# A change to a kernel

A Trainium2 kernel in raw Bass. Each change is traced through the code before it is run; then its result is given, and at the end why.

## The inputs

From the reference program:

~~~python
D_MODEL = 1024
BATCH = 1
SEQ = 512
DEPTH = 2
MLA_HEADS = 8
MLA_Q_LORA = 256
MLA_KV_LORA = 128
MLA_NOPE = 64
MLA_ROPE = 32
MLA_V = 64
SWA_HEADS = 8
SWA_KV_HEADS = 2
SWA_HEAD_DIM = 64
SWA_WINDOW = 128
SB_HEADS = 8
SB_HEAD_DIM = 64
D_FF = 4 * D_MODEL
BLOCK = 128
ROPE_THETA = 10000.0
EPS = 1e-6
N_BRANCHES = 3
MIX_A = MLA_HEADS * MLA_V
MIX_B = SWA_HEADS * SWA_HEAD_DIM
MIX_C = SB_HEADS * SB_HEAD_DIM
SPLIT_SIZES = (
    MLA_Q_LORA, MLA_KV_LORA, MLA_ROPE,
    SWA_HEADS * SWA_HEAD_DIM, SWA_KV_HEADS * SWA_HEAD_DIM, SWA_KV_HEADS * SWA_HEAD_DIM,
    SB_HEADS * SB_HEAD_DIM, SB_HEADS * SB_HEAD_DIM, SB_HEADS * SB_HEAD_DIM,
    N_BRANCHES * D_MODEL,
)
IN_WIDTH = sum(SPLIT_SIZES)
SPLIT_POINTS = [int(v) for v in np.cumsum(SPLIT_SIZES)[:-1]]
kernel_name = "hybrid_mla_swa_sinks_stickbreak_gated"
_drawn_inputs = setup_inputs
def setup_inputs(seed: int = 0) -> dict:
    key = jax.random.key(seed)
    ks = jax.random.split(key, 24)
    f32 = jnp.float32
    def dense(k, fan_in, fan_out):
        return jax.random.normal(k, (DEPTH, fan_in, fan_out), f32) * fan_in ** -0.5
    def gain(k, n):
        return 1.0 + 0.05 * jax.random.normal(k, (DEPTH, n), f32)
    x = jax.random.normal(ks[0], (BATCH, SEQ, D_MODEL), f32)
    start = jax.random.randint(ks[1], (BATCH, 1), 0, 1024, dtype=jnp.int32)
    positions = start + jnp.arange(SEQ, dtype=jnp.int32)[None, :]
    return {
        "x": x,
        "positions": positions,
        "g_mix_pre": gain(ks[2], D_MODEL),
        "w_in": dense(ks[3], D_MODEL, IN_WIDTH),
        "b_gate": 0.02 * jax.random.normal(ks[4], (DEPTH, N_BRANCHES * D_MODEL), f32),
        "g_q_lat": gain(ks[5], MLA_Q_LORA),
        "g_kv_lat": gain(ks[6], MLA_KV_LORA),
        "w_uq": dense(ks[7], MLA_Q_LORA, MLA_HEADS * (MLA_NOPE + MLA_ROPE)),
        "w_ukv": dense(ks[8], MLA_KV_LORA, MLA_HEADS * (MLA_NOPE + MLA_V)),
        "swa_sinks": 0.5 * jax.random.normal(ks[9], (DEPTH, SWA_HEADS), f32),
        "w_o_mla": dense(ks[10], MIX_A, D_MODEL),
        "w_o_swa": dense(ks[11], MIX_B, D_MODEL),
        "w_o_sb": dense(ks[12], MIX_C, D_MODEL),
        "w_out": dense(ks[13], D_MODEL, D_MODEL),
        "g_mix_post": gain(ks[14], D_MODEL),
        "g_mlp_pre": gain(ks[15], D_MODEL),
        "w_up": dense(ks[16], D_MODEL, D_FF),
        "w_down": dense(ks[17], D_FF, D_MODEL),
        "g_mlp_post": gain(ks[18], D_MODEL),
    }
def setup_inputs(seed=0):
    import zlib
    import numpy as np
    out = dict(_drawn_inputs(seed))
    spreads = {}
    factors = {'b_gate': 7.508, 'g_q_lat': 5.988, 'g_kv_lat': 3.084, 'swa_sinks': 7.632}
    for name, (base, spread) in spreads.items():
        noise = np.random.default_rng([zlib.crc32(name.encode()), seed]).standard_normal(out[name].shape)
        drawn = base * np.exp(spread * noise) if base else spread * noise
        out[name] = __import__('jax').numpy.asarray(drawn.astype(out[name].dtype))
    for name, factor in factors.items():
        out[name] = (out[name] * factor).astype(out[name].dtype)
    return out
~~~

## The kernel

This version passes the check below. Parts that the changes do not touch are left out, as marked.

~~~python
from contextlib import ExitStack
import concourse.bass as bass
import numpy as np
from concourse import mybir
ALU = mybir.AluOpType
ACT = mybir.ActivationFunctionType
F32 = mybir.dt.float32
F32R = mybir.dt.float32r
I32 = mybir.dt.int32
P = 128
DEPTH, D, SEQ = 2, 1024, 512
HEADS, HEAD = 8, 64
# ... lines 13 to 126 left out
def trunk(nc, A_x, A_pos, A_w, A_vec, A_const, A_trig, A_first, out):
    x_spill = nc.dram_tensor("x_spill", (P, KT, SEQ), F32).ap()
    now = [0]
    with ExitStack() as ctx:
# ... lines 131 to 278 left out
        c_sum = signal("latent_summed", 3)
        squared = signal("squared", 2 * SQUARES + KT)
        summed = signal("summed", 2 * (SQUARES - 2) + KT)
        sum_all = signal("sum_all", 8)
        rs_guess = signal("rs_guess", 16)
        rs_square = signal("rs_square", 8)
        rs_step = signal("rs_step", 16)
        hf_set = signal("latent_scaled", 3)
        lat_h = signal("latent_hi_ready", 3)
        lat_l = signal("latent_lo_ready", 3)
        hhi = signal("h_hi_ready", 32)
        hlo = signal("h_lo_ready", 32)
        scaled_y = signal("scaled_y", 16)
        res = signal("residual", 16)
        rsq_set = signal("rsq_set", 1)
        y_rsq = signal("y_rsq", 8)
        kr_part = signal("kr_part", 1)
        kr_sum = signal("kr_sum", 1)
        kr_hi = signal("kr_hi", 2)
        kr_lo = signal("kr_lo", 2)
        mq_f = signal("mla_q_f", 8)
        mq_h = signal("mla_q_hi", 8)
        mq_l = signal("mla_q_lo", 8)
        mk_h = signal("mla_k_hi", 8)
        mk_l = signal("mla_k_lo", 4)
        mv_h = signal("mla_v_hi", 4)
        mv_l = signal("mla_v_lo", 4)
        mk_free = signal("first_key_out", 1)
        mv_ones = signal("mla_v_ones", 2)
        trig_r = signal("trig_scaled", 2)
        rp_h = signal("rope_in_hi", 5)
        rp_l = signal("rope_in_lo", 5)
        rot = signal("rotated", 5)
        rot_used = signal("rot_used", 5)
        rp_sum = signal("rope_sum", 5)
        rpo_h = signal("rope_out_hi", 5)
        rpo_l = signal("rope_out_lo", 5)
        wv_h = signal("swa_v_hi", 1)
        wv_ones = signal("swa_v_ones", 2)
        sbh = signal("sb_in_hi", 12)
        sbl = signal("sb_in_lo", 8)
        score_full = signal("score_full", 60)
        shared_half = signal("shared_half", 4)
        shift = signal("score_shifted", 40)
        mx_step = signal("max_step", 64)
        mx_all = signal("max_all", 16)
        p_exp = signal("p_exp", 40)
        p_h = signal("p_hi_ready", 24)
        p_l = signal("p_lo_ready", 24)
        pv_full = signal("pv_full", 24)
        pv_free = signal("pv_free", 24)
        sink_e = signal("sink_exp", 8)
        den = signal("denominator", 8)
        den_inv = signal("den_inv", 32)
        o_h = signal("o_hi_ready", 8)
        o_l = signal("o_lo_ready", 8)
        z_min = signal("z_min", 24)
        z_exp = signal("z_exp", 8)
        z_ln = signal("z_ln", 8)
        z_max = signal("z_max", 24)
        z_mask = signal("z_mask", 32)
        sp_h = signal("sp_hi_ready", 8)
        sp_l = signal("sp_lo_ready", 8)
        later_sum = signal("later_sum", 24)
        later_h = signal("later_hi_ready", 8)
        later_l = signal("later_lo_ready", 8)
        tail_full = signal("tail_full", 24)
        a_exp = signal("a_exp", 24)
        sbo_part = signal("sb_o_part", 8)
        sbo = signal("sb_o_set", 8)
        sbo_h = signal("sb_o_hi", 4)
        sbo_l = signal("sb_o_lo", 4)
        mix_add = signal("mix_add", 16)
        mix_gate = signal("mix_gate", 8)
        gate_set = signal("gate_set", 8)
        gate_c = signal("gate_c", 8)
        gate_step = signal("gate_step", 16)
        bias_less = sem("bias_negated")
        mix_h = signal("mix_hi_ready", 8)
        mix_l = signal("mix_lo_ready", 8)
        u_h = signal("u_hi_ready", 32)
        u_s = signal("u_squared", 32)
        u_l = signal("u_lo_ready", 32)
        def banks_of(n):
            return 3 * n if n < HEADS else 2 * n + HEADS
        def chunk_of(name):
            return C[name] if name in C else C[name[:-1]]
        def tiles_of(*name):
            return [(t, 0, (*name, t)) for t in range(HALF)] \
                + [(t, h, (*name, t, h)) for h in range(2) for t in range(HALF, KT)]
        def cols_of(t, h):
            return HALVES[h] if t >= HALF else ALL
        def square_of(j, t, h):
            return (t, ALL) if j == MPRE else (t + h * (KT - HALF), cols_of(t, h))
        def gathered(j, e):
            return 0 if e == 0 else e + 1 if e < KT - 1 or j == MPRE else e
        def sum_bank(h):
            return pv_bank if h else norm_bank
        def slot(name):
            if name in SIDE:
                return 2, 2 * now[0] + SIDE.index(name)
            if name in LAST_HALF:
                return 3, 2 * now[0] + LAST_HALF.index(name)
            g = now[0] * len(G) + G[name]
            return g % 2, g // 2
        def tile_bank(name):
            return (proj + [side_bank, bank[4]])[slot(name)[0]]
        def k_bank(h):
            return tile_bank(("mla_k", h)) if h else bank[4]
        def k_freed(h):
            return freed(("mla_k", h)) if h else mk_free(1)
        def v_bank(j):
            return (bank[5], bank[7], pv_bank, tile_bank(("mla_v", NB - 1)))[j]
        def freed(name):
            b, n = slot(name)
            return (free + [side_free.sem, half_free.sem])[b], n + 1
        def free_of(name):
            return freed(name)[0]
        def chunk_at(c):
            return RING_AT[now[0] * CHUNKS + c] % RING
        def chunk_in(gc, ring_buffer, side_buffer):
            if gc in RING_AT:
                return ring_buffer[:, RING_AT[gc] % RING, :]
            return side_buffer[:, SIDE_CHUNKS.index(gc) % 2, :]
        def landed(gc):
            if gc in RING_AT:
                n = RING_AT[gc]
                return loaded[n % RING], 16 * (n // RING + (n % RING == 3))
            n = SIDE_CHUNKS.index(gc)
            return side_loaded[n % 2], 16 * (n // 2 + 1)
        def first(buffer, i):
            a, b = FIRST[i]
            return buffer[:, 0:3, :].rearrange("p s k -> p (s k)")[:, 3 * P * a:3 * P * b]
        def vt_at(p):
            return vt[1][:, :] if p else cf[:, 0, :]
        def gated_at(b, t):
            return gate2[:, t, :] if b == 2 and t < 4 else gate[:, t % 2, :]
        def stick_in_hi(p, i):
            return sb0_hi[:, i, :] if p == 0 and i < 2 else sb_hi[p % 2][:, i, :]
        def stick_in_lo(p, i):
            return sb0_lo[:, i, :] if p == 0 and i < 2 else sb_lo[p % 2][:, i, :]
        with nc.Block() as block:
            @block.sync
            def _(sp):
                sp.dma_start(vec_all[:, :], A_vec).then_inc(vec_loaded, 16)
                for t in range(KT):
                    sp.dma_start(x[:, t, :], A_x[:, t, :]).then_inc(x_loaded[t], 16)
                for gc in FETCHED:
                    c = gc % CHUNKS
                    if gc == RING:
                        sp.dma_start(cst_f[:, :], A_const).then_inc(const_loaded, 16)
                    if gc in SIDE_CHUNKS:
                        now[0] = gc // CHUNKS - (c < C["up", 0, 0])
                        sp.wait_ge(*full(T[("o", 2, KT - 1) if c >= C["up", 0, 0] else ("down", GROUPS - 2, KT - 1)] + 1))
                    elif gc >= RING:
                        gone = IN_RING[RING_AT[gc] - RING]
                        now[0] = gone // CHUNKS
                        sp.wait_ge(*full(LAST[gone % CHUNKS] + 1))
                    now[0] = gc // CHUNKS
                    if c in OUT_CHUNKS:
                        t = OUT_CHUNKS.index(c)
                        if t == 0:
                            sp.wait_ge(*full(T["o", 1, KT - 1] + 1))
                            if now[0]:
                                sp.wait_ge(spilled, 16 * KT * now[0])
                        sp.dma_start(x[:, t, :], (x_spill if now[0] else A_x)[:, t, :]).then_inc(x_loaded[t], 16)
# ... lines 445 to 847 left out
            def _(act):
# ... lines 849 to 954 left out
                def stick_in(p, i):
                    name = ("stick", p, i)
                    if i < 2:
                        act.wait_ge(*freed(name))
                        src = tmp[:, :]
                    else:
                        tile_ready(name)
                        act.activation(sb_v[p % 2][:, :, :, 0:HEAD],
                                       tile_bank(name)[:, :].rearrange("p (j r d) -> p j r d", j=NB, r=2), ACT.Copy)\
                           .then_inc(sbh.sem, 1)
                        return
                    act.activation(stick_in_hi(p, i), src, ACT.Copy).then_inc(sbh.sem, 1)
# ... lines 967 to 1080 left out
                for now[0] in range(DEPTH):
# ... lines 1082 to 1111 left out
                    mla_q(1)
                    for j in range(NB - 1):
                        mla_v(j)
                    soft_exp(0)
                    split(C["gate", 0, 2] + 2)
                    soft_hi(0, s_f[:, :], p_hi[:, :])
                    act.wait_ge(bias_less, DEPTH)
                    for h in range(HEADS):
                        if h + 2 < HEADS:
                            mla_q(h + 2)
                        if h == HEADS - 2:
                            rope(0, ("swa_k",), 1.0)
                        if h == HEADS - 1:
                            rope_out(0, wk_hi[:, :])
                            rope(1, ("swa_q", 0), 0.125)
                        soft_out(h)
                        if h + 3 < HEADS:
                            split(C["gate", 0, h + 3] + 2)
                        elif h == HEADS - 3:
                            split(C["swa_k",] + 2)
                        elif h == HEADS - 2:
                            split(C["swa_vt",] + 2)
                        else:
                            split(C["swa_q", 0] + 2)
                        if h + 1 < HEADS:
                            soft_exp(h + 1)
                            soft_hi(h + 1, s_f[:, :], p_hi[:, :])
                        if h % 2:
                            out_hi(h)
                        if h < HEADS - 1:
                            gate_soft(h)
                        if h == HEADS - 4 and now[0] == 0:
                            table_sin(3, SIN, 1, slice(0, P))
                            table_sin(4, COS, 0, slice(0, P))
                            act.preload_act_table_set(LN_EXP)
                    tile_ready(("swa_v",))
                    act.activation(wv_hi[:, :, :, 0:HEAD],
                                   tile_bank(("swa_v",))[:, :].rearrange("p (j v d) -> p j v d", j=NB, v=2),
                                   ACT.Copy).then_inc(wv_h.sem, 1)
                    rope_out(1, wq_hi[:, 0, :])
                    split(C["swa_q", 1] + 2)
                    gate_soft(HEADS - 1)
                    rope(2, ("swa_q", 1), 0.125)
                    rope_out(2, wq_hi[:, 1, :])
                    split(C["swa_q", 2] + 2)
                    for t in range(PAIRS):
                        n = 2 * t
                        if t == 0:
                            rope(3, ("swa_q", 2), 0.125)
                        else:
                            soft_out(HEADS + n - 1)
                        soft_exp(HEADS + n)
                        band_hi(n)
                        if t:
                            out_hi(HEADS + n - 1)
                        split(C["o", 0, t] + 2)
                        split(C[(("swa_q", 3), ("stick", 0, 0), ("stick", 0, 1), ("stick_vt", 0))[t]] + 2)
                        soft_exp(HEADS + n + 1)
                        sink_exp(n)
                        if t < 2:
                            rope_out(t + 3, wq_hi[:, t + 2, :])
                        if t == 0:
                            rope(4, ("swa_q", 3), 0.125)
                        elif t < 3:
                            stick_in(0, t - 1)
                        band_hi(n + 1)
                        soft_out(HEADS + n)
                        sink_exp(n + 1)
                    for p in range(PAIRS):
                        h, more = 2 * p, p + 1 < PAIRS
                        stick_exp(h)
                        stick_ln(h)
                        stick_exp(h + 1)
                        stick_ln(h + 1)
                        if p:
                            stick_part(h - 1)
                        if more:
                            split(C["stick", p + 1, 0] + 2)
                            if p == 0:
                                soft_out(2 * HEADS - 1)
# ... lines 1192 to 1199 stand in the diff
                        if more:
# ... lines 1201 to 1206 stand in the diff
                        stick_hi(h + 1)
                        stick_probs(h)
                        stick_probs_hi(h)
                        split((C["stick_vt", p + 1] if more else C["gate", 2, 2]) + 2)
                        stick_probs(h + 1)
                        stick_part(h)
                        stick_probs_hi(h + 1)
                        split(C["gate", 1, 2 * p] + 2)
                        if more:
                            stick_in(p + 1, 2)
                        else:
                            split(C["gate", 2, 3] + 2)
                        split(C["gate", 1, 2 * p + 1] + 2)
                        split(C["o", 1, p] + 2)
                        for t in (2 * p, 2 * p + 1):
                            gate_sigmoid(1, t, gated_at(1, t)).then_inc(gate_set.sem, 1)
                        if not more:
                            stick_part(h + 1)
                            for t in range(4):
                                gate_sigmoid(2, t, gated_at(2, t)).then_inc(gate_c.sem, 1)
                                if t == 0:
                                    stick_out(p)
                        act.preload_act_table_set(LN_EXP)
                    split(C["o", 2, 0] + 2)
                    mix_high(0)
                    mix_high(1)
                    split(C["o", 2, 1] + 2)
                    for t in range(4, KT):
                        split(C["gate", 2, t] + 2)
                        gate_sigmoid(2, t, gated_at(2, t)).then_inc(gate_c.sem, 1)
                        if t % 2:
                            split(C["o", 2, t // 2] + 2)
                            mix_high(t - 3)
                            mix_high(t - 2)
                    mix_high(KT - 2)
                    mix_high(KT - 1)
                    act.preload_act_table_set(LN_EXP)
                    for t in range(KT):
                        if t < HALF:
                            split(C["out", t] + 2)
                        if t == HALF - 1:
                            split(C["out", KT - 1])
                        out_part(t, 0)
                        if t == HALF - 1:
                            split(C["up", 0, 0])
                        elif t == HALF:
                            split(C["up", 0, 1])
                        elif t == HALF + 1:
                            split(C["up", 0, 2])
                    norm_guess(POST)
                    out_part(HALF, 1)
                    for t in range(KT):
                        act.wait_ge(*res(t // 2 + 1))
                        next_in(t, vec(V_MPRE + t), HALF_A)
                        if t == 0:
                            out_part(HALF + 1, 1)
                        elif t == 3:
                            out_part(HALF + 2, 1)
                        elif t == 5:
                            norm_guess(POST, 1)
                    for t in range(KT):
                        act.wait_ge(*res(KT // 2 + t // 2 + 1))
                        next_in(t, vec(V_MPRE + t), HALF_B)
                        if t == 3:
                            split(C["up", 0, 3])
                    up(0)
                    for g in range(GROUPS - 1):
                        up(g + 1)
                        down(g)
                    for t in range(KT):
                        if t < HALF:
                            split(C["down", GROUPS - 1, t] + 2)
                        if t == HALF - 1:
                            split(C["down", GROUPS - 1, KT - 1])
                        down_part(t, 0)
                        if t == HALF - 1:
                            split(CHUNKS + 0)
                        elif t == HALF:
                            split(CHUNKS + 1)
                        elif t == HALF + 2:
# ... lines 1287 to 1311 left out
            def _(dve):
# ... lines 1313 to 1449 left out
                def out_lo(n):
                    m = n // 2
                    b, q = m // PAIRS, m % PAIRS
                    dve.wait_ge(*o_h(m + 1))
                    dve.tensor_tensor(o_lo[b][:, q, :], of[:, :], o_hi[b][:, q, :].bitcast(F32), ALU.subtract)\
                       .then_inc(o_l.sem, 1)
                def mla_q(h):
                    name = ("mla_q", h)
                    tile_ready(name)
                    if h:
                        dve.wait_ge(*mq_l(h))
                    dve.tensor_tensor(mqf[:, :], tile_bank(name)[:, :], QPE, ALU.mult).then_inc(mq_f.sem, 1)
                    dve.wait_ge(*mq_f(h + 1))
                    dve.sem_inc(free_of(name), 1)
                def mla_qk(h):
                    dve.wait_ge(*mq_h(h + 1))
                    dve.tensor_tensor(mq_lo[:, h % 2, :], mqf[:, :], mq_hi[:, h % 2, :].bitcast(F32), ALU.subtract)\
                       .then_inc(mq_l.sem, 1)
                    if h % 2 == 0:
                        keys = k_bank(h)
                        dve.wait_ge(*mk_h(h + 1))
                        dve.tensor_tensor(mk_lo[0:HEAD, 0, :], keys[0:HEAD, :], mk_hi[0:HEAD, 0, :].bitcast(F32),
                                          ALU.subtract).then_inc(mk_l.sem, 1)
                        dve.wait_ge(*mk_h(h + 2))
                        dve.tensor_tensor(mk_lo[0:HEAD, 1, :], keys[HEAD:P, :], mk_hi[0:HEAD, 1, :].bitcast(F32),
                                          ALU.subtract).then_inc(k_freed(h)[0], 1)
                    split(C["mla", h] + 2)
                def mla_v(j):
                    dve.wait_ge(*mv_h((j + 1) % NB + 1))
                    ins = dve.tensor_tensor(mv_lo[:, j, :, 0:3:2, :],
                                            v_bank(j)[:, :].rearrange("p (q r d) -> p q r d", q=PAIRS, r=2),
                                            mv_hi[:, j, :, 0:3:2, :].bitcast(F32), ALU.subtract)
                    ins.then_inc(mv_l.sem, 1)
                    if j == NB - 1:
                        dve.wait_ge(*mv_l(1))
                        dve.sem_inc(free_of(("mla_v", j)), 1)
                def mla_biggest(h):
                    biggest(h, CAUSAL, score, mx)
                def rope_in(n, name, scale):
                    dve.wait_ge(*rp_h(n + 1))
                    if n:
                        dve.wait_ge(*rot(n))
                    if scale == 1.0:
                        dve.tensor_tensor(rp_lo[:, :], tile_bank(name)[:, :], rp_hi[:, :].bitcast(F32), ALU.subtract)\
                           .then_inc(rp_l.sem, 1)
                    else:
                        dve.scalar_tensor_tensor(out=rp_lo[:, :], in0=tile_bank(name)[:, :], scalar=scale,
                                                 in1=rp_hi[:, :].bitcast(F32), op0=ALU.mult, op1=ALU.subtract)\
                           .then_inc(rp_l.sem, 1)
                    if n:
                        dve.wait_ge(*rpo_l(n))
                    dve.scalar_tensor_tensor(out=ra[:, :], in0=tile_bank(name)[:, :], scalar=scale, in1=cos_r,
                                             op0=ALU.mult, op1=ALU.mult).then_inc(free_of(name), 1)
                def rope_turn(n, name, dst, hi):
                    dve.wait_ge(*rot(n + 1))
                    if n:
                        dve.wait_ge(*rp_sum(n))
                    dve.tensor_tensor(rb[:, :], rot_bank[:, :], sin_r, ALU.mult).then_inc(rot_used.sem, 1)
                    dve.wait_ge(*rot_used(n + 1))
                    dve.wait_ge(*freed(name))
                    dve.tensor_tensor(ra[:, :], ra[:, :], rb[:, :], ALU.add).then_inc(rp_sum.sem, 1)
                    dve.wait_ge(*rpo_h(n + 1))
                    dve.tensor_tensor(dst, ra[:, :], hi.bitcast(F32), ALU.subtract).then_inc(rpo_l.sem, 1)
                def band_biggest(n):
                    biggest(HEADS + n, [BANDED[0], BANDED[2], BANDED[1], BANDED[3]], band[n % 2],
                            bmx[n % 2], vec(V_SINK + n // 2 + 4 * (n % 2)))
                def band_den(n):
                    dve.wait_ge(*pv_full(HEADS + n + 1))
                    dve.wait_ge(*sink_e(n + 1))
                    dve.tensor_tensor(dn[HEAD:P, :], pv_bank[HEAD:P, :], dn[HEAD:P, :], ALU.add).then_inc(den.sem, 1)
                def band_lo(n):
                    probs_lo(HEADS + n, bs_f[n % 2][:, :], bp_hi[:, :], bp_lo[:, :])
                def mixed(t):
                    name = ("o", 0, t)
                    tile_ready(name)
                    dve.wait_ge(*mix_gate(t + 1))
                    dve.tensor_tensor(mix[:, t, :], tile_bank(name)[:, :], mix[:, t, :], ALU.mult)\
                       .then_inc(free_of(name), 1)
                def stick_scaled(p, i):
                    if p or i:
                        dve.wait_ge(*sbl(2 * p + i))
                    scaled(("stick", p, i), tmp[:, :], 0.125 if i == 0 else 1.0)
                def stick_in_low(p, i):
                    dve.wait_ge(*sbh(3 * p + i + 1))
                    dve.tensor_tensor(stick_in_lo(p, i), tmp[:, :], stick_in_hi(p, i).bitcast(F32), ALU.subtract)\
                       .then_inc(sbl.sem, 1)
                def stick_v_low(p):
                    name, v = ("stick", p, 2), sb_v[p % 2]
                    dve.wait_ge(*sbh(3 * p + 3))
                    dve.tensor_tensor(v[:, :, :, HEAD:P], tile_bank(name)[:, :].rearrange("p (j r d) -> p j r d", j=NB, r=2),
                                      v[:, :, :, 0:HEAD].bitcast(F32), ALU.subtract).then_inc(free_of(name), 1)
                def stick_min(h):
                    for b, w in enumerate(STICK_COLS):
                        dve.wait_ge(*score_full(5 * HEADS + 5 * (h // 2) + (2, 4, 5)[b]))
                        if b == 0:
                            dve.wait_ge(*p_l(2 * HEADS + max(h - 1, 0)))
                            if h < 2:
                                dve.wait_ge(*sink_e(HEADS - 1 + h))
                        src, off = stick[h % 2][b]
                        dve.tensor_scalar(fb[h % 2][:, b * SEQ:b * SEQ + w], src[:, off:off + w], 40.0, None, ALU.min)\
                           .then_inc(z_min.sem, 1)
                def stick_max(h):
                    dve.wait_ge(*z_ln(h + 1))
                    for b, w in enumerate(STICK_COLS):
                        src, off = stick[h % 2][b]
                        to = fb[h % 2][:, b * SEQ:b * SEQ + w]
                        dve.tensor_tensor(to, src[:, off:off + w], to, ALU.max).then_inc(z_max.sem, 1)
                def stick_lo(h):
                    b = fb[h % 2]
                    dve.wait_ge(*z_mask(4 * h + 4))
                    if h:
                        dve.wait_ge(*later_l(h))
                    dve.tensor_copy(later_f[:, :].rearrange("p (a c) -> p a c", a=2)[:, :, 0:P],
                                    b[:, 2 * P:10 * P].rearrange("p (a c) -> p a c", a=2)[:, :, 2 * P:3 * P])\
                       .then_inc(later_sum.sem, 1)
                    dve.tensor_tensor(later_f[:, 4 * P:5 * P], b[:, 9 * P:10 * P], b[:, 7 * P:8 * P], ALU.add)\
                       .then_inc(later_sum.sem, 1)
                    dve.wait_ge(*later_sum(3 * h + 2))
                    dve.tensor_tensor(later_f[:, P:3 * P], b[:, 5 * P:7 * P], later_f[:, 3 * P:5 * P], ALU.add)\
                       .then_inc(later_sum.sem, 1)
                    dve.wait_ge(*sp_h(h + 1))
                    dve.tensor_tensor(sp_lo[:, :], b[:, :], sp_hi[:, :].bitcast(F32), ALU.subtract).then_inc(sp_l.sem, 1)
                    dve.wait_ge(*later_h(h + 1))
                    dve.tensor_tensor(later_lo[:, :], later_f[:, 0:5 * P], later_hi[:, :].bitcast(F32), ALU.subtract)\
                       .then_inc(later_l.sem, 1)
                def stick_sum(h):
                    rows = slice(HEAD * (h % 2), HEAD * (h % 2 + 1))
                    dve.wait_ge(*sbo_part(h + 1))
                    dve.tensor_tensor(ra[rows, :], pv_bank[HEAD:P, :], ra[rows, :], ALU.add).then_inc(sbo.sem, 1)
                    dve.wait_ge(*sbo(h + 1))
                    dve.sem_inc(pv_free.sem, 1)
                def stick_out(p):
                    dve.wait_ge(*sbo_h(p + 1))
                    dve.tensor_tensor(o_lo[0][:, p, :], ra[:, :], o_hi[0][:, p, :].bitcast(F32), ALU.subtract)\
                       .then_inc(sbo_l.sem, 1)
                def gate_in(b, t):
                    if (b, t) > (1, 1) and (b == 1 or t > 3):
                        dve.wait_ge(*mix_add(t - 1 if b == 1 else KT + t - 1 if t > 5 else KT + t - 5))
                    scaled(("gate", b, t), gated_at(b, t))
                def gated(b, t):
                    name = ("o", b, t)
                    tile_ready(name)
                    if b == 1:
                        dve.wait_ge(*gate_set(t + 1))
                    else:
                        dve.wait_ge(*gate_c(t + 1))
                    g = gated_at(b, t)
                    dve.tensor_tensor(g, tile_bank(name)[:, :], g, ALU.mult).then_inc(free_of(name), 1)
                def mix_low(t):
                    dve.wait_ge(*mix_h(t + 1))
                    dve.tensor_tensor(mix_lo[:, t, :], mix[:, t, :], mix_hi[:, t, :].bitcast(F32), ALU.subtract)\
                       .then_inc(mix_l.sem, 1)
                def up(g):
                    for t in range(KT):
                        name, n = ("up", g, t), KT * g + t
                        if n > 1:
                            split(C[name] + 2)
                        if g == 1 and t == 4:
                            norm_refine(MPRE)
                            dve.tensor_tensor(rsq[:, :], rstd[:, :], rstd[:, :], ALU.mult).then_inc(rsq_set.sem, 1)
                        if g == GROUPS - 1:
                            tile_ready(name)
                            dve.wait_ge(*u_s(n - 1))
                            dve.wait_ge(*u_h(n - 1))
                            dve.scalar_tensor_tensor(out=relu[:, n % 2, :], in0=tile_bank(name)[:, :], scalar=0.0,
                                                     in1=rstd[:, :], op0=ALU.max, op1=ALU.mult).then_inc(free_of(name), 1)
                        dve.wait_ge(*freed(name))
                        if n > 1:
                            dve.wait_ge(*u_l(n - 1))
                        dve.tensor_tensor(usq[:, n % 2, :], relu[:, n % 2, :], relu[:, n % 2, :], ALU.mult)\
                           .then_inc(u_s.sem, 1)
                        dve.wait_ge(*u_h(n + 1))
# ... lines 1622 to 1684 left out
                for now[0] in range(DEPTH):
# ... lines 1686 to 1773 left out
                            if h == 0:
                                angle_turns(1)
                            elif h == 1:
                                angle_less(1, parts[0:2])
                            elif h == 2:
                                angle_less(1, parts[2:4])
                                angle(1)
                            elif h == 3:
                                angle_ahead(0)
                        if h + 1 < HEADS:
                            probs_lo(h + 1, s_f[:, :], p_hi[:, :], p_lo[:, :])
                        if h + 3 < HEADS:
                            scaled(("gate", 0, h + 3), mix[:, h + 3, :])
                        if h == HEADS - 3:
                            if now[0] == 0:
                                dve.wait_ge(setup_act, 5)
                            dve.tensor_tensor(cos_r, COS, rstd_x[:, :], ALU.mult).then_inc(trig_r.sem, 1)
                            dve.tensor_tensor(sin_r, SIN, rstd_x[:, :], ALU.mult).then_inc(trig_r.sem, 1)
                        if h == HEADS - 2:
                            scaled(("swa_vt",), vt_at(None))
                            rope_turn(0, ("swa_k",), wk_lo[:, :], wk_hi[:, :])
                    dve.wait_ge(*wv_h(1))
                    dve.tensor_tensor(wv_lo[:, :, :, 0:HEAD],
                                      tile_bank(("swa_v",))[:, :].rearrange("p (j v d) -> p j v d", j=NB, v=2),
                                      wv_hi[:, :, :, 0:HEAD].bitcast(F32), ALU.subtract).then_inc(free_of(("swa_v",)), 1)
                    rope_turn(1, ("swa_q", 0), wq_lo[:, 0, :], wq_hi[:, 0, :])
                    out_lo(HEADS - 1)
                    split(C["swa_q", 1] + 2)
                    rope_in(2, ("swa_q", 1), 0.125)
                    for t in range(PAIRS):
                        n = 2 * t
                        band_biggest(n)
                        if t:
                            band_den(n - 1)
                        else:
                            rope_turn(2, ("swa_q", 1), wq_lo[:, 1, :], wq_hi[:, 1, :])
                            split(C["swa_q", 2] + 2)
                            rope_in(3, ("swa_q", 2), 0.125)
                        band_biggest(n + 1)
                        mixed(n)
                        if t:
                            soft_out(HEADS + n - 1)
                        band_lo(n)
                        if t:
                            out_lo(HEADS + n - 1)
                        split(C["o", 0, t] + 2)
                        split(C[(("swa_q", 3), ("stick", 0, 0), ("stick", 0, 1), ("stick_vt", 0))[t]] + 2)
                        mixed(n + 1)
                        if t < 2:
                            rope_turn(t + 3, ("swa_q", t + 2), wq_lo[:, t + 2, :], wq_hi[:, t + 2, :])
                        if t == 0:
                            rope_in(4, ("swa_q", 3), 0.125)
                        elif t < 3:
                            stick_scaled(0, t - 1)
                        band_den(n)
                        band_lo(n + 1)
                        soft_out(HEADS + n)
                        if 0 < t < 3:
                            stick_in_low(0, t - 1)
                    for p in range(PAIRS):
                        h, more = 2 * p, p + 1 < PAIRS
                        stick_min(h)
                        stick_min(h + 1)
                        if p:
                            gated(1, 2 * p - 2)
                            gated(1, 2 * p - 1)
                        else:
                            scaled(("stick_vt", 0), vt_at(0))
                        stick_max(h)
                        if p:
                            stick_sum(h - 1)
                        stick_max(h + 1)
                        if p == 0:
                            band_den(HEADS - 1)
                        if more:
                            split(C["stick", p + 1, 0] + 2)
                            stick_scaled(p + 1, 0)
                            if p == 0:
                                soft_out(2 * HEADS - 1)
                        else:
# ... lines 1854 to 1866 stand in the diff
                            gate_in(2, 1)
                        stick_lo(h + 1)
                        if p:
                            stick_out(p - 1)
                        if more:
                            stick_in_low(p + 1, 1)
                        probs_lo(2 * HEADS + h, fb[0][:, :], p_hi[:, :], p_lo[:, :])
                        if more:
                            split(C["stick_vt", p + 1] + 2)
                            scaled(("stick_vt", p + 1), vt_at(p + 1))
                        else:
                            split(C["gate", 2, 2] + 2)
                            gate_in(2, 2)
                        stick_sum(h)
                        probs_lo(2 * HEADS + h + 1, fb[1][:, :], p_hi[:, :], p_lo[:, :])
                        split(C["gate", 1, 2 * p] + 2)
                        gate_in(1, 2 * p)
                        if more:
                            stick_v_low(p + 1)
                        else:
                            split(C["gate", 2, 3] + 2)
                            gate_in(2, 3)
                        split(C["gate", 1, 2 * p + 1] + 2)
                        gate_in(1, 2 * p + 1)
                        split(C["o", 1, p] + 2)
                    stick_sum(HEADS - 1)
                    gated(1, KT - 2)
                    stick_out(PAIRS - 1)
                    gated(1, KT - 1)
                    for t in range(0, KT, 2):
                        if t > 3:
                            split(C["gate", 2, t] + 2)
                            gate_in(2, t)
                            split(C["gate", 2, t + 1] + 2)
                            gate_in(2, t + 1)
                        split(C["o", 2, t // 2] + 2)
                        gated(2, t)
                        gated(2, t + 1)
                        if t:
                            mix_low(t - 2)
                            mix_low(t - 1)
                    mix_low(KT - 2)
                    mix_low(KT - 1)
                    for t in range(KT):
                        if t < HALF:
                            split(C["out", t] + 2)
                        if t == HALF - 1:
                            split(C["out", KT - 1])
                        gather(POST, t)
                        if t == HALF - 1:
                            split(C["up", 0, 0])
                        elif t == HALF:
                            split(C["up", 0, 1])
                        elif t == HALF + 1:
                            split(C["up", 0, 2])
                    norm_refine(POST)
                    def mlp_lo(t, h):
                        next_lo(t, (2 + h) * KT + t + 1, vec(V_MPRE + t), HALVES[h])
                    for p in range(KT // 2 + 1):
                        residual(p, 0, 0, mlp_lo)
                        if p == 0:
                            gather(POST, HALF, 1)
                        elif p == 1:
                            gather(POST, HALF + 1, 1)
                        elif p == 3:
                            norm_refine(POST, 1)
                    for p in range(KT // 2 + 1):
                        residual(p, 1, 0, mlp_lo)
                        if p == 4:
                            split(C["up", 0, 3])
                    up(0)
                    for g in range(GROUPS - 1):
                        up(g + 1)
                        down(g)
                    more = now[0] + 1 < DEPTH
                    for t in range(KT):
                        if t < HALF:
                            split(C["down", GROUPS - 1, t] + 2)
                        if t == HALF - 1:
                            split(C["down", GROUPS - 1, KT - 1])
# ... lines 1947 to 2105 left out
~~~

## The check

Each version is built for the chip and then run in the instruction-level simulator with its race detector on. The run must end, and the outputs must be finite and agree with the reference within bounds. A version can fail by a data race, a semaphore race, a deadlock, NaN or inf, wrong values, a read of memory that it has not written, or a refusal by the build. The simulator fills memory that was never written with NaN and refuses most reads of bytes that still belong to an earlier tile.

## Change 1, to the kernel above

~~~diff
--- before.py
+++ after.py
@@ -1192,8 +1192,6 @@
                             stick_in(p + 1, 0)
                         else:
                             split(C["gate", 2, 0] + 2)
-                        if p == 0:
-                            stick_in(0, 2)
                         stick_hi(h)
                         if p:
                             stick_out(p - 1)
@@ -1201,6 +1199,7 @@
                             split(C["stick", p + 1, 1] + 2)
                             stick_in(p + 1, 1)
                             if p == 0:
+                                stick_in(0, 2)
                                 out_hi(2 * HEADS - 1)
                         else:
                             split(C["gate", 2, 1] + 2)
@@ -1854,13 +1853,12 @@
                             split(C["gate", 2, 0] + 2)
                             gate_in(2, 0)
                         stick_lo(h)
-                        if p == 0:
-                            stick_v_low(0)
                         if more:
                             stick_in_low(p + 1, 0)
                             split(C["stick", p + 1, 1] + 2)
                             stick_scaled(p + 1, 1)
                             if p == 0:
+                                stick_v_low(0)
                                 out_lo(2 * HEADS - 1)
                         else:
                             split(C["gate", 2, 1] + 2)
~~~

### Trace

1. The diff by hunk:
 - ACT, p loop, lines 1192 on: `if p == 0: stick_in(0, 2)` is removed from before `stick_hi(h)`. It copies the tile `("stick", 0, 2)` into `sb_v[0]` and increments `sbh`.
 - ACT, lines 1201 on: `stick_in(0, 2)` is added after `stick_in(p + 1, 1)` and before `out_hi(15)`.
 - DVE, lines 1854 on: `stick_v_low(0)` is removed from after `stick_lo(h)` and added after `stick_scaled(1, 1)`, before `out_lo(15)`. It waits on `sbh`, writes the other half of `sb_v[0]` and frees the tile's bank.

2. `sbh` numbering. Every `stick_in` increments `sbh` once. `signal("sb_in_hi", 12)` matches 4 pairs times 3 per layer. DVE waits by position: `stick_in_low(p, i)` on `sbh(3 * p + i + 1)`, and `stick_v_low(p)` on `sbh(3 * p + 3)`. So (1,0) waits for 4, (1,1) for 5, and v of pair 0 for 3.

3. ACT order before the change. The `t` loop issues `stick_in(0, 0)` at t=1 and `stick_in(0, 1)` at t=2, giving counts 1 and 2. At p=0 come `stick_in(1, 0)` (3), `stick_in(0, 2)` (4), `stick_hi(0)`, `stick_in(1, 1)` (5), and later `stick_in(1, 2)` (6). The names are therefore already permuted: the count 4 that `stick_in_low(1, 0)` needs came from `stick_in(0, 2)`. `stick_v_low(0)` waited only for 3, which (1,0) meets, but it stood behind `stick_lo(0)`, whose waits `sp_h(1)` and `later_h(1)` look to be raised by `stick_hi(0)`, issued after the copy. The body of `stick_hi` is left out.

4. ACT order after the change: (0,0)=1, (0,1)=2, (1,0)=3, then `stick_hi(0)`, then `split(C["stick", 1, 1] + 2)`, then `stick_in(1, 1)`=4, then `stick_in(0, 2)`=5, then `out_hi(15)`; (1,2)=6 as before. Count 4 now belongs to (1,1).

5. DVE order after the change, p=0: `stick_scaled(1, 0)`, `soft_out(15)`, `stick_lo(0)`, `stick_in_low(1, 0)`, `split(C["stick", 1, 1] + 2)`, `stick_scaled(1, 1)`, `stick_v_low(0)`, `out_lo(15)`.
 Can `stick_in_low(1, 0)` pass? It runs `dve.wait_ge(*sbh(3 * p + i + 1))` = `sbh(4)`. ACT has reached 3 with (1,0). The fourth increment comes from `stick_in(1, 1)`.

6. Can ACT issue `stick_in(1, 1)` before that? With i=1 it runs `act.wait_ge(*freed(name))` for `("stick", 1, 1)`, then reads `tmp`. The release of that tile comes from `scaled(("stick", p, i), tmp[:, :], ...)` inside `stick_scaled(1, 1)`. The body of `scaled` is left out, but no other printed line evacuates this tile, and ACT's wait is what guards its read of `tmp`. `stick_scaled(1, 1)` stands on the DVE queue after `stick_in_low(1, 0)`. It also waits `sbl(2 * p + i)` = `sbl(3)`, whose third increment is the one attached to `stick_in_low(1, 0)`.
 The cycle: DVE at `sbh(4)` needs ACT's `stick_in(1, 1)`; that needs DVE's `stick_scaled(1, 1)`; that is behind the DVE wait, twice over.

7. Can another increment satisfy `freed(("stick", 1, 1))` early? It is count n+1 on one bank's release semaphore, and later tiles of that bank cannot be released before this one. Can `sbh` reach 4 by layer carry-over? In layer 0 there is none, since `signal` sizes count 12 per layer and only `stick_in` increments it in the printed lines. The Trainium skill's architecture page says engines have their own instruction streams and synchronize only through semaphores, so a blocked DVE stream does not skip its wait to reach a later instruction.

8. The remaining place: `stick_v_low(0)` waiting on `sbh(3)`. In the new order that count is met by (1,0), while `sb_v[0]` hi is written at count 5. The read of `v[:, :, :, 0:HEAD]` would have only the count 3, and the wait `freed` of (1,1) does not cover it. That would be an unordered read after write, hence a race. It lies behind the blocked wait on DVE, so it is never issued. Operands and shapes are unchanged by the moves.

9. Weighing: the cycle holds on every schedule in layer 0, p=0, and comes earlier on DVE than the unordered read of `sb_v[0]`. The forecast is a hang, with DVE at `sbh(4)` and ACT at the release of `("stick", 1, 1)`.

Verdict before the run: it deadlocks (chance of passing: 3 in 100).

### Result

The version deadlocked.

~~~text
DeadlockException: Deadlock detected!
simulate(): machine quiescent with 45 timeline(s) still parked — deadlock:
  core 0 I-11026: parked on SemWait { wait: SyncWait { sync_type: semaphore, id: 131, ant_name: Some("tile_free0"), wait_mode: sem_ge_imm, wait_value: Some(22), wait_reg: None }, receive_overhead_ns: 8 }
  core 0 I-13838: parked on SemWait { wait: SyncWait { sync_type: semaphore, id: 180, ant_name: Some("sb_in_hi"), wait_mode: sem_ge_imm, wait_value: Some(4), wait_reg: None }, receive_overhead_ns: 7 }
  core 0 I-16797: parked on SemWait { wait: SyncWait { sync_type: semaphore, id: 131, ant_name: Some("tile_free0"), wait_mode: sem_ge_imm, wait_value: Some(25), wait_reg: None }, receive_overhead_ns: 8 }
  core 0 I-2256: parked on SemWait { wait: SyncWait { sync_type: semaphore, id: 131, ant_name: Some("tile_free0"), wait_mode: sem_ge_imm, wait_value: Some(22), wait_reg: None }, receive_overhead_ns: 29 }
[cut]
~~~

## Trying a fix

Steps 5 and 6 found the cycle: the message's `sb_in_hi` wait for 4 is `stick_in_low(1, 0)`, and a `tile_free0` wait for 22 is likely ACT at `("stick", 1, 1)`. Step 8 found the second slip. The waits need counts 3 and 5 for the new order.

~~~diff
--- before.py
+++ after.py
@@ -1530,10 +1530,10 @@
                     scaled(("stick", p, i), tmp[:, :], 0.125 if i == 0 else 1.0)
                 def stick_in_low(p, i):
-                    dve.wait_ge(*sbh(3 * p + i + 1))
+                    dve.wait_ge(*sbh(3 * p + i + 1 - (p == 1 and i == 0)))
                     dve.tensor_tensor(stick_in_lo(p, i), tmp[:, :], stick_in_hi(p, i).bitcast(F32), ALU.subtract)\
                        .then_inc(sbl.sem, 1)
                 def stick_v_low(p):
                     name, v = ("stick", p, 2), sb_v[p % 2]
-                    dve.wait_ge(*sbh(3 * p + 3))
+                    dve.wait_ge(*sbh(3 * p + 3 + 2 * (p == 0)))
                     dve.tensor_tensor(v[:, :, :, HEAD:P], tile_bank(name)[:, :].rearrange("p (j r d) -> p j r d", j=NB, r=2),
                                       v[:, :, :, 0:HEAD].bitcast(F32), ALU.subtract).then_inc(free_of(name), 1)
~~~

`stick_in_low(1, 0)` passes at 3, so `stick_scaled(1, 1)` can release the tile for ACT. Count 4 is then (1, 1), and 5 is (0, 2), which `stick_v_low(0)` now awaits. `stick_in_low(1, 1)` already waits for 5, which covers its own 4; later counts are unchanged. The remaining risk is a left-out TensorE wait that numbers `sbh` by the old order, or a tile of the same bank filled before (0, 2) is freed. Passing looks likely. Chance of passing: 83 in 100.

The patched version passed the check.

The run confirms that the two renumbered waits end the deadlock without a race or wrong values; it was not run on a chip. The patch cures the fault and keeps both moves. `stick_in_low(1, 1)` still waits for 5 where 4 is its own copy, but `stick_v_low(0)`, earlier on DVE, already waits for 5, so no order is added. Linking the `tile_free0` wait to ACT was a guess that the run did not check, and any left-out TensorE wait on `sbh` is vouched for only by the pass. Neither hunk was tested alone.

## Why change 1 failed

The rule comes from the code: a wait for a count must not include an increment that itself needs something the waiting engine issues later, and that wait, or another order, must cover the producer at its position in the issue order of the raising engine. Before the change `stick_in(0, 2)` stood ahead of `stick_in(1, 1)`, so the fourth increment needed nothing that DVE had yet to issue, and that protected `stick_in_low(1, 0)`. A chip would hang too: the Trainium skill's page on debugging hangs lists unsatisfiable semaphore waits as a cause.

The trace in hindsight. The forecast was right. Step 6 decided it, closing the cycle through `freed(("stick", 1, 1))` and again through `sbl(3)`; its release rests on the unprinted `scaled`, which step 6 says.

Step 8's "would have only the count 3" is false: `stick_in_low(1, 0)`, earlier on DVE, already waits for 4, so 4 would be covered, still short of the 5 that `stick_in(0, 2)` gives. Its race finding stands, though no run showed it; the patched version waits for 5 there and does not have it.

Step 3 rests on the unprinted `stick_hi`, and step 7 on the unprinted `signal` and on a release order it asserts. The parked wait on `sb_in_hi` settles step 7's doubt about an early increment of `sbh`.

To carry over. When a copy that raises a shared counting semaphore moves past another, check every wait on that semaphore against the new issue order. Renumber one that no longer covers its producer by any order, or whose count now includes an increment behind a release that the waiting engine itself must issue later. A higher count than the producer's own is safe where the wait still covers its producer and no increment it includes needs something the waiting engine issues later, as in `stick_in_low(1, 1)`.
